# A change to a kernel

A Trainium2 kernel in Tile. Each change is traced through the code before it is run; then its result is given, and at the end why.

## The reference

~~~python
import jax, jax.numpy as jnp
from jax import lax
import numpy as np
D_MODEL = 1024
BATCH = 1
SEQ = 1024
DEPTH = 1
HEAD_DIM = 64
CONV_HEADS = 4
ATTN_HEADS = 8
SGU_HEADS = 4
CONV_W = CONV_HEADS * HEAD_DIM
ATTN_W = ATTN_HEADS * HEAD_DIM
SGU_W = SGU_HEADS * HEAD_DIM
D_MIX = CONV_W + ATTN_W + SGU_W
D_IN_PROJ = 3 * CONV_W + 3 * ATTN_W + 2 * SGU_W
CONV_WIDTH = 3
Q_BLOCK = 128
CHUNK = 128
D_FF = 4 * D_MODEL
PLE_DIM = 256
EPS = 1e-6
kernel_name = "hybrid_conv_stickbreak_sgu_block"
def rms_norm(x, g):
    xf = x.astype(jnp.float32)
    y = xf * lax.rsqrt(jnp.mean(xf * xf, axis=-1, keepdims=True) + EPS)
    return (y * g.astype(jnp.float32)).astype(x.dtype)
def short_conv(x, w):
    s = x.shape[1]
    xp = jnp.pad(x, ((0, 0), (CONV_WIDTH - 1, 0), (0, 0)))
    out = w[0] * xp[:, 0:s]
    for j in range(1, CONV_WIDTH):
        out = out + w[j] * xp[:, j:j + s]
    return out
def stick_breaking_attention(q, k, v):
    s_len = q.shape[1]
    scale = HEAD_DIM ** -0.5
    outs = []
    for qb in range(s_len // Q_BLOCK):
        start = qb * Q_BLOCK
        end = start + Q_BLOCK
        qi = q[:, start:end].astype(jnp.float32)
        kj = k[:, :end].astype(jnp.float32)
        vj = v[:, :end].astype(jnp.float32)
        z = jnp.einsum('bqhd,bkhd->bhqk', qi, kj) * scale
        t_pos = start + jnp.arange(Q_BLOCK)[:, None]
        s_pos = jnp.arange(end)[None, :]
        causal = s_pos < t_pos
        log_beta = jax.nn.log_sigmoid(z)
        log_rem = jnp.where(causal, jax.nn.log_sigmoid(-z), 0.0)
        suffix = lax.cumsum(log_rem, axis=3, reverse=True) - log_rem
        weights = jnp.where(causal, jnp.exp(log_beta + suffix), 0.0)
        o = jnp.einsum('bhqk,bkhd->bqhd', weights, vj)
        outs.append(o.astype(v.dtype))
    return jnp.concatenate(outs, axis=1)
def spatial_gating(u, v, g_v, w_s, b_s):
    bsz, s_len, _ = u.shape
    v = v.reshape(bsz, s_len, SGU_HEADS, HEAD_DIM)
    v = rms_norm(v, g_v.reshape(SGU_HEADS, HEAD_DIM))
    v = v.reshape(bsz, s_len // CHUNK, CHUNK, SGU_HEADS, HEAD_DIM)
    mask = jnp.tril(jnp.ones((CHUNK, CHUNK), dtype=w_s.dtype))
    w = w_s * mask
    sv = jnp.einsum('gts,bcsge->bctge', w, v) + b_s.T[:, :, None]
    return u * sv.reshape(bsz, s_len, SGU_W)
def setup_inputs(seed: int = 0) -> dict:
    key = jax.random.key(seed)
    ks = jax.random.split(key, 17)
    def nrm(k, shape, scale):
        return jax.random.normal(k, shape, jnp.float32) * scale
    def gain(k, shape):
        return 1.0 + 0.05 * jax.random.normal(k, shape, jnp.float32)
    return {
        "x": nrm(ks[0], (BATCH, SEQ, D_MODEL), 1.0),
        "p": nrm(ks[1], (DEPTH, BATCH, SEQ, PLE_DIM), 1.0),
        "norm1_g": gain(ks[2], (DEPTH, D_MODEL)),
        "w_in": nrm(ks[3], (DEPTH, D_MODEL, D_IN_PROJ), D_MODEL ** -0.5),
        "conv_w": nrm(ks[4], (DEPTH, CONV_WIDTH, CONV_W), CONV_WIDTH ** -0.5),
        "q_norm_g": gain(ks[5], (DEPTH, HEAD_DIM)),
        "k_norm_g": gain(ks[6], (DEPTH, HEAD_DIM)),
        "sgu_norm_g": gain(ks[7], (DEPTH, SGU_W)),
        "sgu_w": nrm(ks[8], (DEPTH, SGU_HEADS, CHUNK, CHUNK), CHUNK ** -0.5),
        "sgu_b": gain(ks[9], (DEPTH, SGU_HEADS, CHUNK)),
        "w_out": nrm(ks[10], (DEPTH, D_MIX, D_MODEL), D_MIX ** -0.5),
        "norm2_g": gain(ks[11], (DEPTH, D_MODEL)),
        "w_ff1": nrm(ks[12], (DEPTH, D_MODEL, D_FF), D_MODEL ** -0.5),
        "w_ff2": nrm(ks[13], (DEPTH, D_FF, D_MODEL), D_FF ** -0.5),
        "norm3_g": gain(ks[14], (DEPTH, D_MODEL)),
        "w_ple_gate": nrm(ks[15], (DEPTH, D_MODEL, D_MODEL), D_MODEL ** -0.5),
        "w_ple_proj": nrm(ks[16], (DEPTH, PLE_DIM, D_MODEL), PLE_DIM ** -0.5),
    }
def reference(x, p, norm1_g, w_in, conv_w, q_norm_g, k_norm_g, sgu_norm_g, sgu_w, sgu_b,
              w_out, norm2_g, w_ff1, w_ff2, norm3_g, w_ple_gate, w_ple_proj):
    bsz, s_len, _ = x.shape
    split_idx = list(np.cumsum([CONV_W, CONV_W, CONV_W, ATTN_W, ATTN_W, ATTN_W, SGU_W]))
    h = x
    for i in range(DEPTH):
        hn = rms_norm(h, norm1_g[i])
        proj = hn @ w_in[i]
        a_b, a_c, a_h, q, k, v, c_u, c_v = jnp.split(proj, split_idx, axis=-1)
        y_a = a_b * short_conv(a_c * a_h, conv_w[i])
        q = rms_norm(q.reshape(bsz, s_len, ATTN_HEADS, HEAD_DIM), q_norm_g[i])
        k = rms_norm(k.reshape(bsz, s_len, ATTN_HEADS, HEAD_DIM), k_norm_g[i])
        v = v.reshape(bsz, s_len, ATTN_HEADS, HEAD_DIM)
        y_b = stick_breaking_attention(q, k, v).reshape(bsz, s_len, ATTN_W)
        y_c = spatial_gating(jax.nn.gelu(c_u, approximate=False),
                             jax.nn.gelu(c_v, approximate=False),
                             sgu_norm_g[i], sgu_w[i], sgu_b[i])
        h = h + jnp.concatenate([y_a, y_b, y_c], axis=-1) @ w_out[i]
        f = jnp.square(jax.nn.relu(rms_norm(h, norm2_g[i]) @ w_ff1[i]))
        h = h + f @ w_ff2[i]
        gate = jax.nn.sigmoid(rms_norm(h, norm3_g[i]) @ w_ple_gate[i])
        h = h + gate * (p[i] @ w_ple_proj[i])
    return h
_drawn_inputs = setup_inputs
def setup_inputs(seed=0):
    import zlib
    import numpy as np
    out = dict(_drawn_inputs(seed))
    spreads = {}
    factors = {'q_norm_g': 5.839, 'k_norm_g': 5.822, 'sgu_norm_g': 5.89, 'sgu_b': 4.35, 'norm3_g': 35.417}
    for name, (base, spread) in spreads.items():
        noise = np.random.default_rng([zlib.crc32(name.encode()), seed]).standard_normal(out[name].shape)
        drawn = base * np.exp(spread * noise) if base else spread * noise
        out[name] = __import__('jax').numpy.asarray(drawn.astype(out[name].dtype))
    for name, factor in factors.items():
        out[name] = (out[name] * factor).astype(out[name].dtype)
    return out
~~~

## The kernel

This version passes the check below.

~~~python
from contextlib import ExitStack
import concourse.bass as bass
import concourse.tile as tile
from concourse import mybir
from concourse._compat import with_exitstack
F32 = mybir.dt.float32
F32R = mybir.dt.float32r
AF = mybir.ActivationFunctionType
ALU = mybir.AluOpType
AX = mybir.AxisListType
P = 128
T = 1024
D = 1024
KT = D // P
HT = 512
HD = 64
PLE = 256
NCH = 4
EPS = 1e-6
STAGES = 7
WBUFS = 20
SLOTS = 56
UNITS = [(0, 3), (3, 3), (6, 2)]
@with_exitstack
def hybrid_block(ctx: ExitStack, tc: tile.TileContext, a: dict):
    nc = tc.nc
    PSUM = bass.MemoryType.PSUM
    const = ctx.enter_context(tc.tile_pool(name="const", bufs=1))
    wp = ctx.enter_context(tc.tile_pool(name="wp", bufs=WBUFS))
    stp = ctx.enter_context(tc.tile_pool(name="stp", bufs=STAGES))
    sp = ctx.enter_context(tc.tile_pool(name="sp", bufs=SLOTS))
    tp = ctx.enter_context(tc.tile_pool(name="tp", bufs=6))
    small = ctx.enter_context(tc.tile_pool(name="small", bufs=4))
    dram = ctx.enter_context(tc.tile_pool(name="dram", bufs=1, space=bass.MemoryType.DRAM))
    ps_mm = ctx.enter_context(tc.tile_pool(name="ps_mm", bufs=2, space=PSUM))
    ps_z = ctx.enter_context(tc.tile_pool(name="ps_z", bufs=2, space=PSUM))
    ps_tr = ctx.enter_context(tc.tile_pool(name="ps_tr", bufs=3, space=PSUM))
    ps_av = ctx.enter_context(tc.tile_pool(name="ps_av", bufs=1, space=PSUM))
    n_of = [0]
    def name(s):
        n_of[0] += 1
        return f"{s}_{n_of[0]}"
    def slot(s, dt=F32, shape=(P, HT)):
        return sp.tile(list(shape), dt, tag="slot", name=name(s))
    def stage(src, cols=HT, queue=nc.sync):
        t = stp.tile([P, HT], F32, tag="stage", name=name("stage"))[:, :cols]
        queue.dma_start(t, src)
        return t
    def pair(s, shape=(P, HT)):
        return slot(s + "_hi", F32R, shape), slot(s + "_lo", F32R, shape)
    def halves(s, dt=F32, shape=(P, HT)):
        return [slot(s, dt, shape) for _ in range(2)]
    def tmp(s, dt=F32, shape=(P, HT)):
        return tp.tile(list(shape), dt, tag="tmp", name=name(s))
    def half_tmp(s, dt=F32):
        return tp.tile([P, 256], dt, tag="half", name=name(s), bufs=3)
    def bank(pool, s):
        return pool.tile([P, HT], F32, tag=pool.name, name=name(s))
    av_bank = bank(ps_av, "av")
    av_of, turn_of = [0], [0]
    def wide_bank(s):
        turn_of[0] ^= 1
        return bank((ps_mm, ps_z)[turn_of[0]], s)
    half = [slice(0, HT), slice(HT, T)]
    def block(t):
        return t // 4, slice(t % 4 * P, (t % 4 + 1) * P)
    ident = const.tile([P, P], F32, name="ident")
    nc.gpsimd.memset(ident, 0.0)
    nc.gpsimd.affine_select(out=ident, in_=ident, pattern=[[-1, P]], base=0,
                            channel_multiplier=1, compare_op=ALU.not_equal, fill=1.0)
    ones = const.tile([P, P], F32, name="ones")
    nc.gpsimd.memset(ones, 1.0)
    mhalf = const.tile([P, 8], F32, name="mhalf")
    nc.gpsimd.memset(mhalf, -0.5)
    def load_const(key, shape):
        t = const.tile(list(shape), F32, name=f"c_{key}")
        nc.gpsimd.dma_start(t, a[key])
        return t
    g1 = load_const("g1", [P, KT])
    g2 = load_const("g2", [P, KT])
    g3 = load_const("g3", [P, KT])
    gq = load_const("gq", [P, 1])
    gk = load_const("gk", [P, 1])
    def split(src, hi, lo, scale=None, low=nc.vector):
        if scale is None:
            nc.scalar.copy(hi, src)
            low.tensor_tensor(out=lo, in0=src, in1=hi, op=ALU.subtract)
        else:
            nc.scalar.activation(hi, src, AF.Copy, scale=scale)
            nc.vector.scalar_tensor_tensor(out=lo, in0=src, scalar=scale, in1=hi,
                                           op0=ALU.mult, op1=ALU.subtract)
    def load_w(src, cols, low=nc.vector):
        st = stage(src, cols)
        hi = wp.tile([P, 384], F32R, tag="w", name=name("whi"))
        lo = wp.tile([P, 384], F32R, tag="w", name=name("wlo"))
        split(st, hi[:, :cols], lo[:, :cols], low=low)
        return hi, lo
    def load_units(src):
        out = []
        for u0, n in UNITS:
            hi, lo = load_w(src[:, u0 * P:(u0 + n) * P], n * P)
            out += [(hi[:, i * P:(i + 1) * P], lo[:, i * P:(i + 1) * P]) for i in range(n)]
        return out
    def product(ps, terms, first=True, last=True):
        for i, ((lh, ll), (rh, rl)) in enumerate(terms):
            nc.tensor.matmul(ps, lh, rh, start=first and i == 0, stop=False)
            nc.tensor.matmul(ps, lh, rl, start=False, stop=False)
            nc.tensor.matmul(ps, ll, rh, start=False, stop=last and i == len(terms) - 1)
    def cols(parts, sl):
        return parts[0][:, sl], parts[1][:, sl]
    def power_mhalf(out, in_, n):
        nc.gpsimd.tensor_tensor(out=out, in0=in_, in1=mhalf[:, :n], op=ALU.pow)
    def square_sum(acc, src, first, eng=nc.gpsimd):
        if first:
            nc.scalar.activation(acc, src, AF.Square)
        else:
            sq = tmp("sq")
            nc.scalar.activation(sq, src, AF.Square)
            eng.tensor_tensor(out=acc, in0=acc, in1=sq, op=ALU.add)
    def mean_square(acc, s):
        ps = bank(ps_tr, "ms_ps")
        for t in range(4):
            nc.tensor.matmul(ps[:, 2 * t:2 * t + 2], acc[:, t * P:(t + 1) * P], ones[:, :2],
                             start=True, stop=True)
        ms = small.tile([P, 4], F32, tag=f"ms{s}", name=name("ms"), bufs=1)
        nc.vector.tensor_scalar(out=ms, in0=ps.rearrange("p (t two) -> p t two", two=2)[:, :4, 0],
                                scalar1=1.0 / D, scalar2=EPS, op0=ALU.mult, op1=ALU.add)
        r = small.tile([P, 4], F32, tag=f"r{s}", name=name("r"), bufs=1)
        power_mhalf(r, ms, 4)
        return ms, r
    def spread(r, R):
        diag = slot("diag", shape=(P, 4, P))
        nc.vector.tensor_tensor(
            out=diag, in0=ident.unsqueeze(1).broadcast_to([P, 4, P]),
            in1=r.unsqueeze(2).broadcast_to([P, 4, P]), op=ALU.mult)
        ps = bank(ps_tr, "R_ps")
        nc.tensor.matmul(ps, ones, diag.rearrange("p t c -> p (t c)"), start=True, stop=True)
        nc.scalar.copy(R, ps)
        return R
    def root_spread(acc, s, R):
        return spread(mean_square(acc, s)[1], R)
    S1 = halves("S1")
    xn = [[None, None] for _ in range(KT)]
    ms1e, r1, r1h = [], [], []
    def normalize(h):
        for k in range(KT):
            xt = stage(a["xT"][k * P:(k + 1) * P, half[h]])
            xn[k][h] = pair("xn")
            split(xt, *xn[k][h], scale=g1[:, k:k + 1])
            square_sum(S1[h], xt, k == 0, nc.vector)
            yield 1
    def root(h):
        ms, r = mean_square(S1[h], f"1{h}")
        r1h.append(r)
        nc.vector.tensor_scalar_mul(ms, ms, EPS)
        for t in range(4):
            ms1e.append(ms[:, t:t + 1])
            r1.append(r[:, t:t + 1])
    attn_scope = ExitStack()
    at = attn_scope.enter_context(tc.tile_pool(name="at", bufs=2))
    lo_p, hi_p = slice(0, HD), slice(HD, P)
    emitted, waiting = [0], []
    def later(units, piece):
        waiting.append((emitted[0] + units, piece))
    def stream(*gens):
        for g in gens:
            for units in g:
                emitted[0] += units
                yield units
                while waiting and waiting[0][0] <= emitted[0]:
                    units = waiting.pop(0)[1]()
                    emitted[0] += units
                    yield units
        while waiting:
            yield waiting.pop(0)[1]()
    def take(gen, units):
        while units > 0:
            got = next(gen, None)
            if got is None:
                return
            units -= got
            yield got
    def weave(first, first_total, second, second_total):
        done = [0, 0]
        while True:
            if done[0] * second_total <= done[1] * first_total:
                got = next(first, None)
                if got is None:
                    return
                done[0] += got
            else:
                done[1] += next(second, 1000)
    heads = {}
    y_dram = dram.tile([6, 2, P, HT], F32, name="y_dram")
    def project(pr):
        wk = [load_w(a["w_qkv"][pr, k], 384, nc.gpsimd if pr else nc.vector) for k in range(KT)]
        QS = [[None, None], [None, None]]
        KH = [[None, None], [None, None]]
        KL = [None, None]
        V = [None] * 4
        low_q = [None, None]
        heads[pr] = QS, KH, KL, V, low_q
        for t in range(KT):
            th, ts = block(t)
            if t % 4 == 0:
                KL[th] = slot("KL", F32R)
                KH[0][th] = slot("KH", F32R)
                QS[0][th] = slot("QS", F32R)
                low_q[th] = slot("q_lo", F32R)
                QS[1][th] = slot("QS", F32R)
                KH[1][th] = slot("KH", F32R)
            ps = bank(ps_mm, "qkv_ps")[:, :384]
            for k0 in range(0, KT, 2):
                product(ps, [(cols(xn[k][th], ts), wk[k]) for k in (k0, k0 + 1)],
                        k0 == 0, k0 == KT - 2)
                yield 18
            sq = half_tmp("qk_sq")
            nc.scalar.activation(sq, ps[:, :256], AF.Square)
            ss = small.tile([P, 4], F32, tag="ss", name=name("ss"))
            nc.vector.tensor_reduce(out=ss, in_=sq.rearrange("p (h d) -> p h d", d=HD),
                                    axis=AX.X, op=ALU.add)
            nc.vector.tensor_scalar(out=ss, in0=ss, scalar1=1.0 / HD, scalar2=ms1e[t],
                                    op0=ALU.mult, op1=ALU.add)
            rs = small.tile([P, 4], F32, tag="rs", name=name("rs"))
            power_mhalf(rs, ss, 4)
            if t % 2 == 0:
                qk = tp.tile([P, 2, 256], F32, tag="qk", name=name("qk"), bufs=2)
            nc.vector.tensor_tensor(
                out=qk[:, t % 2].rearrange("p (h d) -> p h d", d=HD),
                in0=ps[:, :256].rearrange("p (h d) -> p h d", d=HD),
                in1=rs.unsqueeze(2).broadcast_to([P, 4, HD]), op=ALU.mult)
            if t % 2 == 0:
                V[t // 2] = slot("V", F32R, (P, 2, 2, 2, HD))
            v = V[t // 2][:, t % 2]
            split(ps[:, 256:].rearrange("p (h d) -> p h d", d=HD), v[:, :, 0], v[:, :, 1], scale=r1[t])
            if t % 2 == 1:
                later(72, lambda t=t, qk=qk: turn_qk(heads[pr], t, qk))
    def turn_qk(head, t, qk):
        QS, KH, KL, _, low_q = head
        th = t // 4
        tr = bank(ps_tr, "qk_tr")
        for i in range(2):
            for j in range(2):
                o = j * 256 + i * P
                nc.tensor.transpose(tr[:, o:o + P], qk[:, i, j * P:(j + 1) * P], ident)
        ws = slice((t % 4 - 1) * P, (t % 4 + 1) * P)
        split(tr[:, :256], QS[0][th][:, ws], low_q[th][:, ws], scale=gq)
        split(tr[:, 256:], KH[0][th][:, ws], KL[th][:, ws], scale=gk)
        if t % 4 == 3:
            nc.scalar.copy(KH[1][th][hi_p], KH[0][th][hi_p])
            nc.scalar.copy(KH[1][th][lo_p], KH[0][th][hi_p])
            nc.scalar.copy(KH[0][th][hi_p], KH[0][th][lo_p])
            nc.vector.tensor_copy(QS[1][th][hi_p], QS[0][th][hi_p])
            nc.vector.tensor_copy(QS[1][th][lo_p], low_q[th][hi_p])
            nc.vector.tensor_copy(QS[0][th][hi_p], low_q[th][lo_p])
        return 8
    PROJECT = KT * 72 + 32
    def attend(pr):
        QS, KH, KL, V, _ = heads[pr]
        yb = halves("y_b")
        weights = {}
        def stick(hh, g):
            own = slice(hh * HD, (hh + 1) * HD)
            weights[hh, g] = []
            for t in (2 * g, 2 * g + 1):
                W = (t + 1) * P
                th, ts = block(t)
                diag = slice(t * P, W)
                rem = at.tile([P, T], F32, tag="rem", name=name("rem"), bufs=3)
                wt = at.tile([P, T], F32, tag="wt", name=name("wt"), bufs=4)
                for kh in reversed(range(th + 1)):
                    n = min(HT, W - kh * HT)
                    ks = slice(kh * HT, kh * HT + n)
                    z = bank(ps_z, "z")[:, :n]
                    nc.tensor.matmul(z, QS[hh][th][:, ts], KH[hh][kh][:, :n],
                                     start=True, stop=False)
                    nc.tensor.matmul(z, QS[hh][th][own, ts], KL[kh][own, :n],
                                     start=False, stop=True)
                    nc.scalar.activation(rem[:, ks], z, AF.Sigmoid, scale=-HD ** -0.5)
                    nc.scalar.activation(wt[:, ks], z, AF.Sigmoid, scale=HD ** -0.5)
                for buf, fill in ((rem, 1.0), (wt, 0.0)):
                    nc.gpsimd.affine_select(
                        out=buf[:, diag], in_=buf[:, diag], pattern=[[-1, P]], base=0,
                        channel_multiplier=1, compare_op=ALU.is_gt, fill=fill)
                back = rem[:, :W][:, ::-1]
                nc.vector.tensor_tensor_scan(out=back, data0=back, data1=back, initial=1.0,
                                             op0=ALU.mult, op1=ALU.bypass)
                (nc.vector if t % 2 else nc.gpsimd).tensor_tensor(
                    out=wt[:, :W - 1], in0=wt[:, :W - 1], in1=rem[:, 1:W], op=ALU.mult)
                weights[hh, g].append(wt)
                yield 2 * (t + 1) + 10
        def gather(hh, g):
            own = slice(hh * HD, (hh + 1) * HD)
            wts = weights.pop((hh, g))
            av_of[0] ^= 1
            av = av_bank[:, av_of[0] * 256:(av_of[0] + 1) * 256]
            def turn(j):
                tr = bank(ps_tr, "w_tr")
                n = 0
                parts = []
                for kb in (2 * j, 2 * j + 1):
                    first = 0 if kb <= 2 * g else 1
                    parts.append((kb, n, first))
                    for i in range(first, 2):
                        nc.tensor.transpose(tr[:, n:n + P], wts[i][:, kb * P:(kb + 1) * P], ident)
                        n += P
                hi, lo = tmp("wT_hi", F32R), tmp("wT_lo", F32R)
                split(tr[:, :n], hi[:, :n], lo[:, :n])
                return parts, hi, lo, n // P
            turned = []
            for j in range(-2, g + 1):
                if j + 2 <= g:
                    turned.append(turn(j + 2))
                    yield 2 * turned[-1][3] + 10
                if j < 0:
                    continue
                parts, hi, lo, _ = turned.pop(0)
                for kb, o, first in parts:
                    m = 256 - first * P
                    lhs = V[kb // 2][:, kb % 2, hh].rearrange("p two d -> p (two d)")
                    for part in (hi, lo):
                        nc.tensor.matmul(av[:, first * P:], lhs, part[:, o:o + m],
                                         start=kb == 0 and part is hi,
                                         stop=kb == 2 * g + 1 and part is lo)
                yield 8
            low = half_tmp("av_lo")
            nc.scalar.copy(low[:HD], av[HD:])
            nc.vector.tensor_tensor(out=yb[g // 2][own, (g % 2) * 256:(g % 2 + 1) * 256],
                                    in0=av[:HD], in1=low[:HD], op=ALU.add)
            if hh == 1 and g % 2 == 0:
                nc.sync.dma_start(y_dram[pr, g // 2], yb[g // 2])
        steps = [(0, g) for g in range(4)] + [(1, g) for g in reversed(range(4))]
        yield from stick(*steps[0])
        for i, step in enumerate(steps):
            if i + 1 < len(steps):
                yield from stick(*steps[i + 1])
            yield from gather(*step)
    ATTEND = 2 * (72 + 8 * 10 + 72 + 10 * 10 + 80)
    gs_b = const.tile([P, 256], F32, name="gs_b")
    nc.gpsimd.dma_start(gs_b, a["sgu_g"].partition_broadcast(P))
    sgb = load_const("sgu_b", [P, 4])
    cw = load_const("conv_w", [P, 2, 3])
    def gating():
        wsT = slot("wsT", shape=(P, 4, P))
        nc.sync.dma_start(wsT, a["sgu_wT"])
        nc.gpsimd.affine_select(out=wsT, in_=wsT, pattern=[[0, 4], [1, P]], base=0,
                                channel_multiplier=-1, compare_op=ALU.is_ge, fill=0.0)
        ws = pair("ws", (P, 4, P))
        split(wsT, *ws)
        wk = vu_parts
        def mix(th, vp, vu):
            turned = [slot("y_c") for _ in range(2)]
            for j in range(2):
                ps = bank(ps_tr, "sv").rearrange("p (g n) -> p g n", g=2)
                yc = tmp("yc", shape=(P, 4, 2, HD))
                for i in range(2):
                    g = 2 * j + i
                    product(ps[:, i], [((ws[0][:, g], ws[1][:, g]), (vp[0][:, g], vp[1][:, g]))])
                    for c in range(2):
                        nc.vector.scalar_tensor_tensor(
                            out=yc[:, 2 * c:2 * c + 2, i],
                            in0=ps[:, i, c * P:(c + 1) * P].rearrange("p (t e) -> p t e", e=HD),
                            scalar=sgb[:, g:g + 1], in1=vu[c][:, :, 256 + g * HD:256 + (g + 1) * HD],
                            op0=ALU.add, op1=ALU.mult)
                later(30 + 20 * j, lambda j=j, yc=yc: turn_c(th, j, yc, turned[j]))
            return 24
        def turn_c(th, j, yc, y):
            tr = bank(ps_tr, "c_tr")
            for t in range(4):
                nc.tensor.transpose(tr[:, t * P:(t + 1) * P],
                                    yc[:, t].rearrange("p g e -> p (g e)"), ident)
            nc.scalar.copy(y, tr)
            nc.sync.dma_start(y_dram[4 + j, th], y)
            return 8
        for t in range(KT):
            th, ts = block(t)
            ps = wide_bank("vu_ps")
            for k in range(KT):
                product(ps, [(cols(xn[k][th], ts), wk[k])], k == 0, k == KT - 1)
                yield 12
            if t % 4 == 0:
                root(th)
                yield 1
            if t % 4 == 0:
                vp = [at.tile([P, 4, 4 * HD], F32R, tag="rem", name=name("vn"), bufs=3)
                      for _ in range(2)]
                vus = []
            if t % 2 == 0:
                vus.append(at.tile([P, 2, HT], F32, tag="wt", name=name("vu"), bufs=4))
            vu = vus[-1][:, t % 2]
            nc.scalar.activation(vu, ps, AF.Gelu, scale=r1[t])
            v = vu[:, :256]
            v4 = v.rearrange("p (g e) -> p g e", e=HD)
            sq = half_tmp("v_sq")
            nc.scalar.activation(sq, v, AF.Square)
            ss = small.tile([P, 4], F32, tag="vss", name=name("vss"))
            nc.vector.tensor_reduce(out=ss, in_=sq.rearrange("p (g e) -> p g e", e=HD),
                                    axis=AX.X, op=ALU.add)
            nc.vector.tensor_scalar(out=ss, in0=ss, scalar1=1.0 / HD, scalar2=EPS,
                                    op0=ALU.mult, op1=ALU.add)
            rs = small.tile([P, 4], F32, tag="vrs", name=name("vrs"))
            power_mhalf(rs, ss, 4)
            nc.vector.tensor_tensor(out=v4, in0=v4, in1=rs.unsqueeze(2).broadcast_to([P, 4, HD]),
                                    op=ALU.mult)
            nc.vector.tensor_tensor(out=v, in0=v, in1=gs_b, op=ALU.mult)
            here = slice(t % 4 * HD, (t % 4 + 1) * HD)
            split(v4, vp[0][:, :, here], vp[1][:, :, here])
            if t % 4 == 3:
                later(170, lambda th=th, vp=vp, vu=vus: mix(th, vp, vu))
    y_a = []
    def convolve():
        R1 = [spread(r, slot("R1")) for r in r1h]
        yield 32
        for i in range(2):
            u = halves("cv_u")
            acc = halves("cv_acc")
            y_a.append(acc)
            for which in ("c", "h", "b"):
                wu = load_units(a["w_conv"]["chb".index(which) * 2 + i])
                for h in range(2):
                    ps = bank(ps_mm, "cv_ps")
                    for k in range(KT):
                        product(ps, [(wu[k], xn[k][h])], k == 0, k == KT - 1)
                        yield 12
                    if which == "c":
                        nc.vector.tensor_tensor(out=u[h], in0=ps, in1=R1[h], op=ALU.mult)
                    elif which == "h":
                        nc.vector.tensor_tensor(out=u[h], in0=ps, in1=u[h], op=ALU.mult)
                        nc.gpsimd.tensor_tensor(out=u[h], in0=u[h], in1=R1[h], op=ALU.mult)
                        nc.scalar.activation(acc[h], u[h], AF.Copy, scale=cw[:, i, 2:3])
                        for back in (1, 2):
                            w = cw[:, i, 2 - back:3 - back]
                            spans = [(u[h][:, :HT - back], acc[h][:, back:])]
                            if h:
                                spans.append((u[0][:, HT - back:], acc[1][:, :back]))
                            for src, dst in spans:
                                nc.vector.scalar_tensor_tensor(out=dst, in0=src, scalar=w, in1=dst,
                                                               op0=ALU.mult, op1=ALU.add)
                        nc.gpsimd.tensor_tensor(out=acc[h], in0=acc[h], in1=R1[h], op=ALU.mult)
                    else:
                        nc.vector.tensor_tensor(out=acc[h], in0=ps, in1=acc[h], op=ALU.mult)
    CONVOLVE = 6 * 2 * KT * 12
    pp_dram = dram.tile([KT, P, T], F32, name="pp_dram")
    p_parts = [[None, None], [None, None]]
    wple = []
    for h in range(2):
        for k in range(2):
            st = stage(a["pT"][k * P:(k + 1) * P, half[h]])
            if h == 0:
                wple.append([load_w(a["w_ple_proj"][k * P:(k + 1) * P, :384], 384)])
            p_parts[k][h] = pair("p")
            split(st, *p_parts[k][h])
    for c0, n in UNITS[1:]:
        for k in range(2):
            wple[k].append(load_w(a["w_ple_proj"][k * P:(k + 1) * P, c0 * P:(c0 + n) * P], n * P))
    vu_parts = []
    first_half = normalize(0)
    for n in range(KT):
        next(first_half)
        st = stage(a["w_vu"][n])
        vu_parts.append(pair("vu"))
        split(st, *vu_parts[n])
        pp = at.tile([P, T], F32, tag="wt", name=name("pp"), bufs=4)
        for h in range(2):
            ps = wide_bank("pp_ps")
            product(ps, [(cols(wple[k][n // 3], slice(n % 3 * P, (n % 3 + 1) * P)), p_parts[k][h])
                         for k in range(2)])
            (nc.vector.tensor_copy if h else nc.scalar.copy)(pp[:, half[h]], ps)
        nc.gpsimd.dma_start(pp_dram[n], pp)
    for _ in normalize(1):
        pass
    alone = stream(gating(), project(0))
    fill = stream(project(1), project(2), project(3), convolve())
    for _ in alone:
        pass
    for pr in range(4):
        weave(attend(pr), ATTEND, fill, PROJECT if pr < 3 else CONVOLVE * 0.7)
    y = [[], []]
    def bring(h):
        i = len(y[h])
        src = stage(y_dram[i, h]) if i < 6 else y_a[i - 6][h]
        y[h].append(pair("y"))
        split(src, *y[h][-1])
    for i in range(7):
        bring(0)
        for _ in take(fill, CONVOLVE * 0.3 / 7):
            pass
    for _ in fill:
        pass
    bring(0)
    attn_scope.close()
    late = ctx.enter_context(tc.tile_pool(name="late", bufs=14))
    def late_slot(s):
        return late.tile([P, HT], F32, tag="late", name=name(s))
    def again(src):
        return stage(src, queue=nc.gpsimd)
    S2 = halves("S2")
    h_res = [[None, None] for _ in range(KT)]
    hn = [[None, None] for _ in range(KT)]
    R2 = [[], []]
    for h in range(2):
        for n in range(KT):
            if h == 1 and n == 2:
                R2[0].append(root_spread(S2[0], "20", late_slot("R2")))
            wu = load_units(a["w_out"][n])
            xt = again(a["xT"][n * P:(n + 1) * P, half[h]])
            ps = wide_bank("o_ps")
            product(ps, [(wu[k], y[h][k]) for k in range(KT)])
            if h == 0:
                bring(1)
            hr = h_res[n][h] = late_slot("h") if n < 6 else slot("h")
            nc.vector.tensor_tensor(out=hr, in0=ps, in1=xt, op=ALU.add)
            hn[n][h] = pair("hn")
            split(hr, *hn[n][h], scale=g2[:, n:n + 1])
            square_sum(S2[h], hr, n == 0)
    h3 = [[None, None] for _ in range(KT)]
    R3 = [[], []]
    n_chunks = 4 * D // P // NCH
    def feed_up(i):
        wu = load_units(a["w_ff1"][i])
        f = []
        for h in range(2):
            ps = wide_bank("f_ps")
            product(ps, [(wu[k], hn[k][h]) for k in range(KT)])
            t1 = tmp("f1")
            if not R2[h]:
                R2[h].append(root_spread(S2[h], f"2{h}", late_slot("R2")))
            nc.vector.scalar_tensor_tensor(out=t1, in0=ps, scalar=0.0, in1=R2[h][0],
                                           op0=ALU.max, op1=ALU.mult)
            t2 = tmp("f2")
            nc.scalar.activation(t2, t1, AF.Square)
            fh = pair("f")
            nc.scalar.activation(fh[0], t1, AF.Square)
            nc.vector.tensor_tensor(out=fh[1], in0=t2, in1=fh[0], op=ALU.subtract)
            f.append(fh)
        return f
    def feed_down(c, f, wu, n, h):
        ps = wide_bank("d_ps")
        product(ps, [(wu[n % 2 * NCH + k], f[k][h]) for k in range(NCH)])
        nc.vector.tensor_tensor(out=h_res[n][h], in0=ps, in1=h_res[n][h], op=ALU.add)
    ahead = []
    for c in range(n_chunks):
        f = ahead + [feed_up(c * NCH + i) for i in range(len(ahead), NCH)]
        if c < n_chunks - 1:
            ahead = [feed_up((c + 1) * NCH)]
            for n2 in range(KT // 2):
                wu = load_units(a["w_ff2"][c, n2])
                for n in (2 * n2, 2 * n2 + 1):
                    for h in range(2):
                        feed_down(c, f, wu, n, h)
        else:
            S3 = halves("S3")
            for h in range(2):
                for n in range(KT):
                    if h == 1 and n == 2:
                        R3[0].append(root_spread(S3[0], "30", slot("R3")))
                    if n % 2 == 0:
                        wu = load_units(a["w_ff2"][c, n // 2])
                    feed_down(c, f, wu, n, h)
                    h3[n][h] = pair("h3")
                    split(h_res[n][h], *h3[n][h], scale=g3[:, n:n + 1])
                    square_sum(S3[h], h_res[n][h], n == 0)
    for n0 in range(0, KT, 2):
        wus = [load_units(a["w_ple_gate"][n]) for n in (n0, n0 + 1)]
        for h in range(2):
            for n in (n0, n0 + 1):
                pp = again(pp_dram[n][:, half[h]])
                last = n == KT - 1 and h == 1
                for c in (slice(0, 256), slice(256, HT)) if last else (slice(0, HT),):
                    ps = wide_bank("g_ps")[:, c]
                    product(ps, [(wus[n - n0][k], cols(h3[k][h], c)) for k in range(KT)])
                    if not R3[h]:
                        R3[h].append(root_spread(S3[h], f"3{h}", slot("R3")))
                    gt = tmp("gt")[:, c]
                    nc.vector.tensor_tensor(out=gt, in0=ps, in1=R3[h][0][:, c], op=ALU.mult)
                    nc.scalar.activation(gt, gt, AF.Sigmoid)
                    nc.vector.tensor_tensor(out=gt, in0=gt, in1=pp[:, c], op=ALU.mult)
                    ot = tmp("ot")[:, c]
                    nc.vector.tensor_tensor(out=ot, in0=gt, in1=h_res[n][h][:, c], op=ALU.add)
                    queue = nc.sync if n0 == KT - 2 else nc.gpsimd
                    queue.dma_start(a["out"][n * P:(n + 1) * P, half[h]][:, c], ot)
def kernel(**inputs):
    import numpy as np
    import concourse.bacc as bacc
    from concourse.bass_utils import run_bass_kernel_spmd
    i = {k: np.asarray(v) for k, v in inputs.items()}
    w_in = i["w_in"][0]
    q0, k0, v0, u0, s0 = 768, 1280, 1792, 2304, 2560
    def per_k(w):
        return w.reshape(-1, P, w.shape[1])
    def blocks(w):
        n = w.shape[1] // P
        return w.reshape(KT, P, n, P).transpose(2, 1, 0, 3).reshape(n, P, KT * P)
    def chunk_blocks(w):
        n_chunks = w.shape[0] // (NCH * P)
        r = w.reshape(n_chunks, NCH, P, KT // 2, 2, P)
        return r.transpose(0, 3, 2, 4, 1, 5).reshape(n_chunks, KT // 2, P, 2 * NCH * P)
    def column(g):
        return g.reshape(-1, P).T
    qkv = [np.concatenate([w_in[:, o + pr * P:o + (pr + 1) * P] for o in (q0, k0, v0)], axis=1)
           for pr in range(4)]
    arrays = {
        "xT": i["x"][0].T,
        "pT": i["p"][0, 0].T,
        "g1": column(i["norm1_g"][0]),
        "g2": column(i["norm2_g"][0]),
        "g3": column(i["norm3_g"][0]),
        "gq": np.concatenate([i["q_norm_g"][0]] * 2)[:, None],
        "gk": np.concatenate([i["k_norm_g"][0]] * 2)[:, None],
        "w_qkv": np.stack([per_k(w) for w in qkv]),
        "w_vu": per_k(np.concatenate([w_in[:, s0:], w_in[:, u0:s0]], axis=1)),
        "w_conv": np.concatenate([blocks(w_in[:, 256:512]), blocks(w_in[:, 512:768]),
                                  blocks(w_in[:, :256])]),
        "conv_w": i["conv_w"][0].reshape(3, 2, P).transpose(2, 1, 0),
        "sgu_g": i["sgu_norm_g"][0],
        "sgu_wT": i["sgu_w"][0].transpose(2, 0, 1),
        "sgu_b": i["sgu_b"][0].T,
        "w_out": blocks(np.concatenate([i["w_out"][0][256:], i["w_out"][0][:256]])),
        "w_ff1": blocks(i["w_ff1"][0]),
        "w_ff2": chunk_blocks(i["w_ff2"][0]),
        "w_ple_gate": blocks(i["w_ple_gate"][0]),
        "w_ple_proj": i["w_ple_proj"][0],
    }
    arrays = {k: np.ascontiguousarray(v) for k, v in arrays.items()}
    nc = bacc.Bacc("TRN2", target_bir_lowering=False, num_devices=1)
    a = {k: nc.dram_tensor(f"in_{k}", v.shape, F32, kind="ExternalInput").ap()
         for k, v in arrays.items()}
    a["out"] = nc.dram_tensor("out_T", (D, T), F32, kind="ExternalOutput").ap()
    with tile.TileContext(nc, schedule_with_timeline_sim=True) as tc:
        hybrid_block(tc, a)
    r = run_bass_kernel_spmd(nc, [{f"in_{k}": v for k, v in arrays.items()}], core_ids=[0])
    return np.ascontiguousarray(r.results[0]["out_T"].T)[None]
~~~

## The check

Each version is built for the chip and then run in the instruction-level simulator with its race detector on. The run must end, and the outputs must be finite and agree with the reference within bounds. A version can fail by a data race, a semaphore race, a deadlock, NaN or inf, wrong values, a read of memory that it has not written, or a refusal by the build. The simulator fills memory that was never written with NaN and refuses most reads of bytes that still belong to an earlier tile. Tile gives a tile its slot at its first write; tiles of one tag take their slots in the order in which the code first writes them, while other ready work may be reordered; a deadlock over slots is found when the kernel is built.

## Change 1, to the kernel above

~~~diff
--- before.py
+++ after.py
@@ -20,6 +20,7 @@
 STAGES = 7
 WBUFS = 20
 SLOTS = 56
+WARM = 8
 UNITS = [(0, 3), (3, 3), (6, 2)]
 @with_exitstack
 def hybrid_block(ctx: ExitStack, tc: tile.TileContext, a: dict):
@@ -64,12 +65,15 @@
     half = [slice(0, HT), slice(HT, T)]
     def block(t):
         return t // 4, slice(t % 4 * P, (t % 4 + 1) * P)
+    ones = const.tile([P, P], F32, name="ones")
+    nc.gpsimd.memset(ones, 1.0)
+    warm = bank(ps_tr, "warm")
+    for _ in range(WARM):
+        nc.tensor.matmul(warm[:, :P], ones, ones, start=True, stop=True)
     ident = const.tile([P, P], F32, name="ident")
     nc.gpsimd.memset(ident, 0.0)
     nc.gpsimd.affine_select(out=ident, in_=ident, pattern=[[-1, P]], base=0,
                             channel_multiplier=1, compare_op=ALU.not_equal, fill=1.0)
-    ones = const.tile([P, P], F32, name="ones")
-    nc.gpsimd.memset(ones, 1.0)
     mhalf = const.tile([P, 8], F32, name="mhalf")
     nc.gpsimd.memset(mhalf, -0.5)
     def load_const(key, shape):
@@ -193,7 +197,8 @@
     heads = {}
     y_dram = dram.tile([6, 2, P, HT], F32, name="y_dram")
     def project(pr):
-        wk = [load_w(a["w_qkv"][pr, k], 384, nc.gpsimd if pr else nc.vector) for k in range(KT)]
+        wk = [load_w(a["w_qkv"][pr, k], 384, nc.gpsimd if pr and k % 2 else nc.vector)
+              for k in range(KT)]
         QS = [[None, None], [None, None]]
         KH = [[None, None], [None, None]]
         KL = [None, None]
@@ -234,7 +239,7 @@
             v = V[t // 2][:, t % 2]
             split(ps[:, 256:].rearrange("p (h d) -> p h d", d=HD), v[:, :, 0], v[:, :, 1], scale=r1[t])
             if t % 2 == 1:
-                later(72, lambda t=t, qk=qk: turn_qk(heads[pr], t, qk))
+                later(140, lambda t=t, qk=qk: turn_qk(heads[pr], t, qk))
     def turn_qk(head, t, qk):
         QS, KH, KL, _, low_q = head
         th = t // 4
~~~

### Trace

1. Hunks, in order.
   - `WARM = 8` is a new constant.
   - `ones` and its memset move ahead of `ident`. A `warm` tile of tag `ps_tr` takes eight matmuls.
   - In `project`, even `k` of pairs 1-3 now subtract on `nc.vector` instead of `nc.gpsimd`.
   - `later(72, ...)` becomes `later(140, ...)` for `turn_qk`, which writes QS, KH, KL and low_q and reads `qk` (tag "qk", `bufs=2`).

2. Warm matmuls: who writes `ones`? `nc.gpsimd.memset(ones, 1.0)` stands before them. Output `warm[:, :P]` is 128 fp32 columns, within one bank, and every matmul has `start=True`. PSUM stays at 2+2+3+1 = 8 banks. Nothing reads `warm`, and its slot is released to later `ps_tr` tiles. Closed by the memset line.

3. `nc.vector` subtract: `st` and `hi` are in SBUF, both over 128 partitions from 0, and `lo` is F32R, the form pair 0 already names. The operands are legal and Tile orders the engines. Closed.

4. Does the longer delay exhaust "qk"? One t is four yields of 18 = 72. The turn queued at the end of t=1 is due 140 later and fires by the fourth yield of t=3 (144 where no other piece is emitted between), before t=4 writes a third `qk` tile. Two buffers suffice. Closed by `if t % 2 == 0: qk = tp.tile(...)`.

5. Head-of-line effect in `alone`: `waiting[0]` alone is tested, so `turn_c` pieces can sit behind a `turn_qk`. They hold two `yc` tiles of tag "tmp" out of six. `project` uses tags "half" and "qk", so nothing there wants a third. `alone` is drained by `while waiting`. Pair 0 is therefore complete before `attend(0)`. Closed.

6. Is the last turn of pair 1 emitted before `attend(1)` reads its results? Units of `fill`, from 0:
   - t=1 ends at 144, due 284. It fires at 288 and the count becomes 296.
   - t=3's turn is due 436. It fires at 440, then 448.
   - t=5's turn is due 588. It fires at 592, then 600.
   - t=7's turn is queued at 600, due 740. `project(1)` is then over, so it waits inside `project(2)`: 618, 636, 654, 672, 690, 708, 726, 744. It fires after 744.

7. Where does the first weave stop? `ATTEND` = 2·404 = 808, which matches the yields: per head 152 for `stick` and 72+100+80 for `gather`. `PROJECT` = 576+32 = 608. `attend(0)` finishes only once done[1] ≥ 608, which `fill` reaches at 618. In the second weave, t=7's turn is emitted only on the `next` after done[1] = 744−618 = 126.

8. When does `attend(1)` touch `th` = 1? `stick(0,0)` yields 12+14 = 26, `stick(0,1)` 16+18 (total 60), `gather(0,0)` 16+8 (total 84). The next step is `stick(0,2)`, t=4. It is taken when 84·608 ≤ done[1]·808, so done[1] ≥ 63.2, which is reached at 72. That is well before 126.

9. What do those matmuls read? `QS[0][1][:, ts]` and `KH[0][1][:, :128]`, all 128 partitions. The turn of t=5 wrote those columns, so the bytes are not unwritten. The head rearrangement is still missing: `if t % 4 == 3:` runs in t=7's turn only, with `nc.scalar.copy(KH[0][th][hi_p], KH[0][th][lo_p])` and `nc.vector.tensor_copy(QS[0][th][hi_p], low_q[th][hi_p...lo_p])`. Correction of that quotation: the source is `low_q[th][lo_p]`. Until then the upper 64 partitions hold the other head's q and k. So z of t=4 is head 0's score plus head 1's score, without the low-q correction. Tile follows program order for conflicting accesses to a tile, so the later copies merely wait for these reads.

10. Check of the model with 72: turns fire at 216, 368 and 520; t=7 ends at 600 and its turn is due 672, which is 54 into the second weave. 54 < 63.2, so the old delay got there in time. The disagreement comes from 140 alone.

11. Does an unwritten read come as well? t=5 uses columns 0-255, also written by t=5's turn. `stick(0,3)`, t=6, starts at done[0] = 126+50 = 176, needing done[1] ≥ 132.4. At 126 it is not yet allowed, so the `next` emits t=7's turn (134) first. Columns 256-511 are thus written in time. `QS[1][1]` and `KH[1][1]` are used only for hh=1, later still.

12. Slots and deadlock: z of t=4 depends on t=5's turn only, and t=7's copies wait for those reads. No cycle appears. Sigmoids keep the wrong scores finite.

13. Weighing: the warm-up and the engine choice close. The delayed turn makes rows of blocks 4 and 5 for the first head of pair 1 use mixed scores on every schedule, since it is program order. The gains of about 5.8 on q and k make the error large. The forecast is finite wrong values.

Verdict before the run: it gives wrong values (chance of passing: 4 in 100).

### Result

The version gave wrong values.

~~~text
output 0 (1, 1024, 1024): relative error 8.455e-02 (under 2e-2 is asked for); farthest at (0, 726, 716): -6.852151870727539 for -2.625903367996216
~~~

## Trying a fix

Steps 6 to 9 found it: row 726 lies in block 5 (640-767), whose first-head scores precede t=7's rearrangement in program order. `later(140, ...)` is the fault, in pairs 2 and 3 also; only the last turn needs 72, so earlier ones keep 140.

~~~diff
--- before.py
+++ after.py
@@ -240,5 +240,5 @@
             split(ps[:, 256:].rearrange("p (h d) -> p h d", d=HD), v[:, :, 0], v[:, :, 1], scale=r1[t])
             if t % 2 == 1:
-                later(140, lambda t=t, qk=qk: turn_qk(heads[pr], t, qk))
+                later(140 if t < KT - 1 else 72, lambda t=t, qk=qk: turn_qk(heads[pr], t, qk))
     def turn_qk(head, t, qk):
         QS, KH, KL, _, low_q = head
~~~

Pair 1's t=7 turn is due at 672 and emitted 54 units into the second weave, bringing `done[1]` to 62, before the 63.2 that t=4 needs. Pair 2 repeats this; pair 3's turn comes 48 units into the fourth weave, before 83.8. Turns of t=1, 3 and 5 still each precede the second `qk` tile after their own, and no tile is added. A second value fault hidden under the first remains a small risk. Chance of passing: 95 in 100.

The patched version passed the check.

The run confirms finite values within bounds; it was not run on a chip, and does not isolate pairs 2 and 3. The patch cures the fault, giving up the 140 delay for each pair's t=7. "only the last turn needs 72" is too strong: by count 72 is the largest delay that fits pair 1, and a shorter one would fit too. No other printed place needs mending.

## Why change 1 failed

Tile orders dependent accesses to a tile as the code emits them, so a copy emitted later cannot serve an earlier read. In the passing kernel only the count protected these reads: at the pace of the weave `later(72, ...)` issued the copies ahead of them, and no drain of `waiting` stands before the weaves of pairs 1 to 3. The emitted program itself used the wrong operands, so a chip would compute the same wrong scores.

The trace in hindsight. The trace's forecast was right. Steps 6 to 9 decided it; their counts (600, 740, 744, 126, 63.2) hold on recount, as do steps 10 and 11.

Step 9 is false where "z of t=4 is head 0's score plus head 1's score". That holds only for `kh` = 1, 128 of 640 columns; for `kh` = 0, `KH[0][0]` is already rearranged, so the extra term is head 1's q times head 0's k. Step 12 is false for the same reason where "z of t=4 depends on t=5's turn only": for `kh` = 0 it also reads `KH[0][0]` and `KL[0]`, which the turns of t=1 and t=3 wrote. Those were emitted earlier, so its conclusion of no cycle stands.

Step 13 names only "the first head of pair 1". By count pairs 2 and 3 are hit too: pair 2 again at 126, and pair 3 with its turn due 108 units into a weave that allows t=4 at 84 and t=5 at 108.

The patched version keeps 140 for t=1, 3 and 5, so the longer delay of those turns did no harm in the check.

To carry over. When a delay in a queue of deferred code pieces grows, count in emission units when each piece is issued, and compare that with the first read of what the piece writes. The last piece of a producer needs the most care, since a piece left over at the end of one weave may fall behind that read.
